# A change to a kernel

A Trainium2 kernel in Tile for eight cores. Each change is traced through the code before it is run; then its result is given, and at the end why.

## The inputs

From the reference program:

~~~python
D_MODEL = 1024
BATCH = 1
SEQ = 512
DEPTH = 2
N_MEM = 256
EPS = 1e-6
POOL_WINDOWS = (2, 4, 8, 16)
POOL_MAX_W = max(POOL_WINDOWS)
POOL_GROUPS = len(POOL_WINDOWS)
POOL_WIDTH = D_MODEL // 2
POOL_GROUP_DIM = POOL_WIDTH // POOL_GROUPS
SGU_WIDTH = D_MODEL // 2
SGU_GROUPS = 4
SGU_GROUP_DIM = SGU_WIDTH // SGU_GROUPS
SGU_CHUNK = 128
EVEN_IN = POOL_WIDTH + 2 * SGU_WIDTH
DIL_HEADS = 8
DIL_HEAD_DIM = 64
DIL_WIDTH = DIL_HEADS * DIL_HEAD_DIM
DIL_PAIRS = ((128, 1), (512, 4), (2048, 16))
DIL_BLOCK = 128
ROPE_THETA = 500000.0
ROPE_DIM = DIL_HEAD_DIM // 4
RET_HEADS = 4
RET_HEAD_DIM = 128
RET_WIDTH = RET_HEADS * RET_HEAD_DIM
RET_CHUNK = 128
RET_THETA = 10000.0
ODD_SIZES = (DIL_WIDTH, DIL_WIDTH, DIL_WIDTH, RET_WIDTH, RET_WIDTH, RET_WIDTH, RET_WIDTH)
ODD_IN = sum(ODD_SIZES)
XATTN_HEADS = 4
XATTN_HEAD_DIM = D_MODEL // XATTN_HEADS
D_FF = -(-8 * D_MODEL // (3 * 256)) * 256
N_EVEN = (DEPTH + 1) // 2
N_ODD = DEPTH // 2
_drawn_inputs = setup_float32
def setup_float32(seed: int = 0) -> dict:
    key = jax.random.key(0)
    ks = iter(jax.random.split(key, 32))
    f32 = jnp.float32
    def normal(shape, fan_in):
        return jax.random.normal(next(ks), shape, f32) * (fan_in ** -0.5)
    def gain(shape):
        return 1.0 + 0.02 * jax.random.normal(next(ks), shape, f32)
    return {
        "x": jax.random.normal(next(ks), (BATCH, SEQ, D_MODEL), f32),
        "mem": jax.random.normal(next(ks), (BATCH, N_MEM, D_MODEL), f32),
        "even_mix_norm": gain((N_EVEN, D_MODEL)),
        "even_w_in": normal((N_EVEN, D_MODEL, EVEN_IN), D_MODEL),
        "pool_w": normal((N_EVEN, POOL_GROUPS, POOL_GROUP_DIM, POOL_GROUP_DIM), POOL_GROUP_DIM),
        "pool_scale": gain((N_EVEN, POOL_WIDTH)),
        "sgu_norm": gain((N_EVEN, SGU_WIDTH)),
        "sgu_w": normal((N_EVEN, SGU_GROUPS, SGU_CHUNK, SGU_CHUNK), SGU_CHUNK),
        "sgu_b": gain((N_EVEN, SGU_GROUPS, SGU_CHUNK)),
        "even_w_out": normal((N_EVEN, POOL_WIDTH + SGU_WIDTH, D_MODEL), POOL_WIDTH + SGU_WIDTH),
        "odd_mix_norm": gain((N_ODD, D_MODEL)),
        "odd_w_in": normal((N_ODD, D_MODEL, ODD_IN), D_MODEL),
        "odd_w_out": normal((N_ODD, DIL_WIDTH + RET_WIDTH, D_MODEL), DIL_WIDTH + RET_WIDTH),
        "xattn_norm": gain((DEPTH, D_MODEL)),
        "mem_norm": gain((DEPTH, D_MODEL)),
        "xattn_wq": normal((DEPTH, D_MODEL, D_MODEL), D_MODEL),
        "xattn_wkv": normal((DEPTH, D_MODEL, 2 * D_MODEL), D_MODEL),
        "xattn_wo": normal((DEPTH, D_MODEL, D_MODEL), D_MODEL),
        "ffn_norm": gain((DEPTH, D_MODEL)),
        "ffn_w_gate_up": normal((DEPTH, D_MODEL, 2 * D_FF), D_MODEL),
        "ffn_w_down": normal((DEPTH, D_FF, D_MODEL), D_FF),
        "final_norm": gain((D_MODEL,)),
    }
def setup_float32(seed=0):
    import zlib
    import numpy as np
    out = dict(_drawn_inputs(seed))
    spreads = {}
    factors = {'even_mix_norm': 3.057,
     'pool_scale': 4.463,
     'sgu_norm': 8.0,
     'sgu_b': 6.559,
     'odd_mix_norm': 4.555,
     'xattn_norm': 8.0,
     'mem_norm': 8.0,
     'ffn_norm': 3.24,
     'final_norm': 2.754}
    for name, (base, spread) in spreads.items():
        noise = np.random.default_rng([zlib.crc32(name.encode()), seed]).standard_normal(out[name].shape)
        drawn = base * np.exp(spread * noise) if base else spread * noise
        out[name] = __import__('jax').numpy.asarray(drawn.astype(out[name].dtype))
    for name, factor in factors.items():
        out[name] = (out[name] * factor).astype(out[name].dtype)
    return out
def setup_inputs():
    return {k: jnp.asarray(v).astype(jnp.bfloat16) for k, v in setup_float32(0).items()}
~~~

## The kernel

This version passes the check below. Parts that the changes do not touch are left out, as marked.

~~~python
import numpy as np
import concourse.bass as bass
from concourse import mybir
from concourse.replica_groups import PhysicalAddress, get_dma_mask_from_physical, logical_to_physical_core_id
F16, BF, F32 = mybir.dt.float16, mybir.dt.bfloat16, mybir.dt.float32
ACT = mybir.ActivationFunctionType
ALU = mybir.AluOpType
AX = mybir.AxisListType
RG = [list(range(8))]
EPS = 1e-6
DFF, HID = 2816, 352
HC = [(0, 128), (128, 128), (256, 96)]
PIECES = [(0, 4), (4, 6), (6, 7), (7, 8)]
GPS = [(0, 2), (2, 4), (4, 8)]
LNEXP = "natural_log_exp_and_others"
SILU = "silu_and_others"
def input_shard_spec():
    return {"ffn_w_down": (None, ("core_a", "core_b", "hbm"), None)}
def _tables():
    t = {}
    pb = np.zeros((8, 128, 3, 256), np.float32)
    for r in range(8):
# ... lines 23 to 37 left out
    C = np.ones((64, 512)); S = np.zeros((64, 512))
# ... lines 39 to 46 left out
    C = np.concatenate([np.cos(ang), np.cos(ang)]); S = np.concatenate([-np.sin(ang), np.sin(ang)])
# ... lines 48 to 53 left out
    D = []
# ... lines 55 to 68 left out
def kernel(tc, ins, outs):
    nc = tc.nc
    V, A, G, T, SP = nc.vector, nc.scalar, nc.gpsimd, nc.tensor, nc.sync
    out = outs[0]
    tabs = {k: nc.inline_tensor(np.ascontiguousarray(v), name=f"tab_{k}") for k, v in _tables().items()}
    pid = nc.sync.partition_id()
# ... lines 75 to 77 left out
    def after(b, dep):
        tc.add_manual_dep(b.ins, dep.ins.name, mybir.DependencyInfo(mybir.DependencyClass.Sync, mybir.DependencyReason.DATA), reason="throttle")
    ET = mybir.EngineType
# ... lines 81 to 89 left out
    ):
        def ps(shape, dt=F32, nm="ps"):
            return pp.tile(shape, dt, name=nm, tag="ps")
        def psq(shape, dt=F32, nm="pq"):
            return pq.tile(shape, dt, name=nm, tag="pq")
        def xchg(parts):
            with tc.collective(replica_groups=RG, shared_outs=[d for _, d, _, _ in parts], sems=len(parts)) as cc:
                for sem, (kind, d, s, pat) in zip(cc.sems, parts):
                    inc = cc.remote_dma_broadcast_einops(d, s, remote_sem=sem, **{kind: pat})
                    cc.wait_inc(sem, inc, acquire=[d])
        wz = cp.tile([128, 512], F16, name="wz")
        V.memset(wz[:], 0.0)
        scr = cp.tile([128, 8], F32, name="scr")
        def warm(n):
            pz = pw.tile([128, 512], F32, name="pw", tag="pw")
            for _ in range(n):
                T.matmul(pz[:], wz[:, 0:128], wz[:], start=True, stop=True)
        x = ins["x"]
        xb = ap.tile([128, 2, 1024], BF, name="xb", tag="hs")
        for a in range(2):
            SP.dma_start(out=xb[:, a, :], in_=x[0, bass.ds(half * 256 + a * 128, 128), :])
        I16t = cp.tile([128, 128], F16, name="I16t"); A.dma_start(out=I16t[:], in_=tabs["ident"][:, :])
        I16 = I16t[:]
        w0 = ins["even_w_in"][0]
        wv0 = ap.tile([128, 8, 512], BF, name="wv0", tag="big")
        gn0 = cp.tile([8, 128], BF, name="gn0")
        A.dma_start(out=gn0[:], in_=ins["even_mix_norm"][:, :].flatten().rearrange("(k p) -> k p", p=128))
        gn = cp.tile([64, 128], BF, name="gn")
# ... lines 118 to 120 left out
        SP.dma_start(out=wv0[:, 0:4, :], in_=w0[0:512, 1024:1536].rearrange("(k p) n -> p k n", p=128))
        xh = ap.tile([16, 1024], BF, name="xh", tag="xh")
        SP.dma_start(out=xh[:], in_=x[0, bass.ds((half * 256 + 496) % 512, 16), :])
        SP.dma_start(out=wv0[:, 4:8, :], in_=w0[512:1024, 1024:1536].rearrange("(k p) n -> p k n", p=128))
        cmask = cp.tile([128, 128], F16, name="cmask")
        SP.dma_start(out=cmask[:], in_=tabs["cmask"][:, :])
        wau = ap.tile([128, 8, 2, 128], BF, name="wau", tag="wau")
        for j in range(2):
            SP.dma_start(out=wau[:, :, j, :], in_=w0[:, bass.ds(head * 128 + j * 512, 128)].rearrange("(k p) n -> p k n", p=128))
        pband = cp.tile([128, 3, 256], F16, name="pband")
        SP.dma_start(out=pband[:], in_=tabs["pband"][bass.ds(pid, 1), :, :, :].rearrange("a p b n -> (a p) b n"))
        sgw = cp.tile([128, 128], BF, name="sgw")
        G.dma_start(out=sgw[:], in_=ins["sgu_w"][0, bass.ds(ghead, 1), :, :].rearrange("g t s -> (g t) s"))
        sgn = cp.tile([128, 128], BF, name="sgn")
        G.dma_start(out=sgn[:], in_=ins["sgu_norm"][0:1, bass.ds(ghead * 128, 128)].broadcast_to([128, 128]))
        rows = cp.tile([1, 2, 128], BF, name="rows")
        G.dma_start(out=rows[:, 0, :], in_=ins["sgu_b"][0, bass.ds(ghead, 1), :])
        G.dma_start(out=rows[:, 1, :], in_=ins["pool_scale"][0:1, bass.ds(ghead * 128, 128)])
        poolw = cp.tile([128, 128], BF, name="poolw")
        G.dma_start(out=poolw[:], in_=ins["pool_w"][0, bass.ds(ghead, 1), :, :].rearrange("g c d -> (g c) d"))
        mem = ap.tile([128, 2, 1024], BF, name="mem", tag="hax")
        def load_xw(l):
            wk = wp.tile([128, 8, 256], BF, name=f"wk{l}", tag="wk")
            wv = wp.tile([128, 8, 256], BF, name=f"wv{l}", tag="wv")
            wq = wp.tile([128, 8, 256], BF, name=f"wq{l}", tag="wq")
            wo = wp.tile([128, 2, 1024], BF, name=f"wo{l}", tag="wo")
            kv = ins["xattn_wkv"][l]
            return (wk, wv, wq, wo), [
                lambda: SP.dma_start(out=wk[:], in_=kv[:, bass.ds(head * 256, 256)].rearrange("(k p) n -> p k n", p=128)),
                lambda: SP.dma_start(out=wq[:], in_=ins["xattn_wq"][l, :, bass.ds(head * 256, 256)].rearrange("(k p) n -> p k n", p=128)),
                lambda: SP.dma_start(out=wv[:], in_=kv[:, bass.ds(head * 256 + 1024, 256)].rearrange("(k p) n -> p k n", p=128)),
                lambda: SP.dma_start(out=wo[:], in_=ins["xattn_wo"][l, bass.ds(head * 256, 256), :].rearrange("(d p) n -> p d n", p=128))]
        def load_ffn(l):
            gu = wp.tile([128, 8, 2, HID], BF, name=f"gu{l}", tag="gu")
            dn = wp.tile([128, 3, 1024], BF, name=f"dn{l}", tag="dn")
            d = []
            for i in range(2):
                for j in range(2):
                    d.append(lambda i=i, j=j: SP.dma_start(out=gu[:, i * 4:i * 4 + 4, j, :], in_=ins["ffn_w_gate_up"][l, i * 512:(i + 1) * 512, bass.ds(pid * HID + j * DFF, HID)].rearrange("(k p) n -> p k n", p=128)))
            d.append(lambda: SP.dma_start(out=dn[:, 0:2, :], in_=ins["ffn_w_down"][l, 0:256, :].rearrange("(a p) n -> p a n", p=128)))
            d.append(lambda: SP.dma_start(out=dn[0:96, 2, :], in_=ins["ffn_w_down"][l, 256:352, :]))
            return (gu, dn), d
        def run(ds, dep=None):
            for d in ds:
                b = d()
                if dep is not None:
                    after(b, dep)
        xw0, xw0d = load_xw(0)
        run(xw0d[0:1])
        wout0 = wp.tile([128, 2, 1024], BF, name="wout0")
        for j in range(2):
            SP.dma_start(out=wout0[:, j, :], in_=ins["even_w_out"][0, bass.ds(head * 128 + j * 512, 128), :])
        xo = ap.tile([64, 1024], BF, name="xo", tag="xo")
# ... lines 174 to 177 left out
        lnc = cp.tile([128, 512], F32, name="lnc")
        dec = cp.tile([128, 512], F16, name="dec")
# ... lines 180 to 182 left out
        ones = cp.tile([128, 128], BF, name="ones")
        V.memset(ones[:], 1.0 / 1024)
        one1 = cp.tile([1, 1], F32, name="one1")
        V.memset(one1[:], 1.0)
        epsc = cp.tile([128, 1], F32, name="epsc")
        V.memset(epsc[:], EPS)
        mhalf = cp.tile([128, 4], F32, name="mhalf")
        V.memset(mhalf[:], -0.5)
        ss = ap.tile([128, 8], F32, name="ss")
# ... lines 192 to 194 left out
        ibf = cp.tile([128, 128], BF, name="ibf")
        V.tensor_copy(ibf[:], I16)
        If = cp.tile([128, 128], F32, name="If")
        V.tensor_copy(If[:], I16)
        gf = cp.tile([128, 9, 8], F32, name="gf")
        pt = psq([128, 8], BF)
        T.transpose(pt[:], gn0[:], ibf[0:8, 0:8])
        V.tensor_copy(gf[:, 0, :], pt[:])
        gx = cp.tile([128, 2, 8], F32, name="gx")
        def rsqrt(dst, src, scale):
            n = src.shape[0]
            A.activation(dst, src, ACT.Ln, bias=epsc[0:n, :], scale=scale)
            A.activation(dst, dst, ACT.Exp, scale=-0.5)
        junk = tp.tile([128, 1024], BF, name="junk", tag="junk", bufs=1)
        junkv = tp.tile([128, 512], BF, name="junkv", tag="junkv", bufs=1)
        junkm = ap.tile([128, 1024], BF, name="junkm", tag="nat")
        rstd = ap.tile([128, 8], F32, name="rstd")
        def pool_rstd(sl, n):
            G.tensor_scalar(rstd[:, sl], ss[:, sl], 1.0 / n, EPS, ALU.mult, ALU.add)
            G.tensor_tensor(rstd[:, sl], rstd[:, sl], mhalf[:, 0:sl.stop - sl.start], ALU.pow)
        def evac_gain(dst, src, gi, n):
            V.tensor_tensor(dst, src, gf[:, gi, :].unsqueeze(2).broadcast_to([128, 8, n]), ALU.mult)
        xT = ap.tile([128, 8, 272], F16, name="xT", tag="rcv")
        vps = [ps([128, 512], nm=f"vp{b}") for b in range(2)]
        def vproj(b, ks):
            for k in ks:
                T.matmul(vps[b][:], xT[:, k, b * 128:(b + 1) * 128], wv0[:, k, :], start=k == 0, stop=k == 7)
# ... lines 222 to 235 left out
        for b in range(2):
            vg = ap.tile([128, 512], F32, name=f"vg{b}", tag=f"vg{b}")
# ... lines 238 to 242 left out
        an = ap.tile([128, 3, 128], F16, name="an")
        un = ap.tile([128, 2, 128], F32, name="un")
# ... lines 245 to 261 left out
        pt = psq([128, 64], BF)
# ... lines 263 to 265 left out
        wsT = ap.tile([128, 128], F16, name="wsT")
        pt = psq([128, 128], BF)
# ... lines 268 to 272 left out
        cols = cp.tile([128, 2], F32, name="cols")
# ... lines 274 to 279 left out
        dT = ap.tile([128, 256], F16, name="dT")
        V.tensor_copy(dT[:], dps[:])
        mxp = ps([128, 2, 128], nm="mxp")
        for b in range(2):
            vn = ap.tile([128, 128], F16, name=f"vn{b}")
# ... lines 285 to 289 left out
        hid0 = ap.tile([128, 2, 256], F16, name="hid0")
        mns = [ap.tile([128, 1024], F16, name=f"mn{a}", tag=("ra", "nat")[a]) for a in range(2)]
# ... lines 292 to 294 left out
        pt = ps([128, 2, 128], F16, nm="ybp")
        for b in range(2):
            yb = ap.tile([128, 128], F16, name=f"yb{b}")
# ... lines 298 to 300 left out
        def mem_T(a):
            pt = psq([128, 8, 128], F16, nm="memp")
            for k in range(8):
                T.transpose(pt[:, k, :], mns[a][:, k * 128:(k + 1) * 128], I16)
            return pt
        def partials(lhs, rhs, evac):
            snd = ap.tile([128, 2, 8, 4, 32], F16, name="psnd", tag="hs")
            rcv = ap.tile([128, 2, 8, 4, 32], F16, name="prcv", tag="prcv")
# ... lines 309 to 317 left out
            return rcv, mm
        def gained(hg, hN, gi, i):
            sl = slice(i * 4, i * 4 + 4)
            V.tensor_tensor(hg[:, sl, :], hN[:, sl, :], gf[:, gi, sl].unsqueeze(2).broadcast_to([128, 4, 64]), ALU.mult)
        def send_half(hs, hN, i):
            hv = hN[:, i * 4:i * 4 + 4, :].rearrange("p k (h t) -> p h k t", h=2)
            hs4 = hs[:, i].rearrange("p (h j) k t -> p h j k t", h=2)
            V.tensor_copy(hs4[:, :, 0], hv)
            V.tensor_copy(hs4[:, :, 1], hs4[:, :, 0])
            V.tensor_copy(hs4[:, :, 2], hs4[:, :, 0])
            A.copy(hs4[:, :, 3], hs4[:, :, 0])
        def add_partials(rcv, hT, gi):
            hN = ap.tile([128, 8, 64], F32, name="hN", tag="hT", bufs=2)
            src = ap.tile([128, 8, 64], F16, name="hg", tag="hg")
            for i in range(2):
                add_half(hN, hT, sum_partials(rcv, i), i)
                gained(src, hN, gi, i)
            return hN, src
        def sum_partials(rcv, i):
            op = ps([128, 2, 4, 32], nm="psum_o")
            for hf in range(2):
                for r in range(4):
                    T.matmul(op[:, hf, :, :], I16, rcv[:, i, hf * 4 + r, :, :].rearrange("p c t -> p (c t)"), start=r == 0, stop=r == 3)
            return op
        def add_half(hN, hT, op, i):
            V.tensor_tensor(hN[:, i * 4:i * 4 + 4, :].rearrange("p c (h t) -> p c h t", h=2),
                            hT[:, i * 4:i * 4 + 4, :].rearrange("p c (h t) -> p c h t", h=2),
                            op[:].rearrange("p h c t -> p c h t"), ALU.add)
        def rms_sq(hT):
            sq = tp.tile([128, 8, 64], BF, name="sq", tag="sq", bufs=1)
            for i in range(2):
                A.activation(sq[:, i * 4:i * 4 + 4, :], hT[:, i * 4:i * 4 + 4, :], ACT.Square)
            return sq
        def rms_mm(sq, bank=None):
            mp = bank() if bank else psq([128, 64], nm="mp")
            for k in range(8):
                T.matmul(mp if bank else mp[:], ones[:], sq[:, k, :], start=k == 0, stop=k == 7)
            return mp
        def mem_k(l, xw, kT, d, ds):
            kp = ps([128, 256], nm="kp")
            for k in range(8):
                mm = T.matmul(kp[:], xw[0][:, k, d * 128:(d + 1) * 128], memT[l][:, k, :], start=k == 0, stop=k == 7)
                if d == 0 and k == 0:
                    run(ds, mm)
            A.copy(kT[:, d, :], kp[:])
            return kT
        def mem_v(l, xw, mid):
            t = ap.tile([128, 2, 256], F16, name="vT", tag="vT")
            for d in range(2):
                kp = ps([128, 256], nm="kp")
                for k in range(8):
                    T.matmul(kp[:], xw[1][:, k, d * 128:(d + 1) * 128], memT[l][:, k, :], start=k == 0, stop=k == 7)
                if d:
                    mid()
                V.tensor_copy(t[:, d, :], kp[:])
            return t
        def mem_qT(wq, ds):
            pts = []
            for d in range(2):
                pt = ps([128, 8, 128], BF, nm="wqp")
                for k in range(8):
                    mm = T.transpose(pt[:, k, :], wq[:, k, d * 128:(d + 1) * 128], ibf[:])
                    if d == 0 and k == 0:
                        run(ds, mm)
                pts.append(pt)
            return pts
        def mem_m(l, kT, wqT):
            M = ap.tile([128, 8, 256], F16, name="M", tag="M", bufs=1)
            for q in range(4):
# ... lines 387 to 391 left out
                if q % 2:
                    V.tensor_tensor(M[:, q * 2:q * 2 + 2, :], mp[:], gx[:, l, q * 2:q * 2 + 2].unsqueeze(2).broadcast_to([128, 2, 256]), ALU.mult)
                else:
                    for i in range(2):
                        A.activation(M[:, q * 2 + i, :], mp[:, i, :], ACT.Copy, scale=gx[:, l, q * 2 + i:q * 2 + i + 1])
            return M, mm
        def mem_n(l, xw, vT):
            wo = xw[3]
            N = ap.tile([128, 2, 1024], F16, name="N", tag="N", bufs=1)
            for ch in range(2):
                for kc in range(2):
                    np_ = ps([128, 512], nm="npz")
                    for d in range(2):
                        T.matmul(np_[:], vT[:, d, kc * 128:(kc + 1) * 128], wo[:, d, ch * 512:(ch + 1) * 512], start=d == 0, stop=d == 1)
                    (V.tensor_copy if kc else A.copy)(N[:, kc, ch * 512:(ch + 1) * 512], np_[:])
            return N
        def xattn_send(sq, hs):
            ha = ap.tile([128, 2, 4, 8, 32], F16, name="hax", tag="hax")
            mp = rms_mm(sq, lambda: pw.tile([128, 512], F32, name="pw", tag="pw")[:, 0:64])
            rs = ap.tile([128, 2, 4, 32], F32, name="rsx", tag="rsx")
            rtmp = tp.tile([128, 64], F32, name="rtmp")
            A.activation(rtmp[:], mp, ACT.Ln, bias=epsc[:])
            A.activation(rs[:], rtmp[:].rearrange("p (h t) -> p h t", h=2).unsqueeze(2).broadcast_to([128, 2, 4, 32]), ACT.Exp, scale=-0.5)
            ra = ap.tile([128, 8, 32], F32, name="rax", tag="rax")
            xchg([("rearrange", ha[:, i], hs[:, i], "R p S k t -> S p k R t") for i in range(2)] + [
                  ("rearrange", ra[:], rs[:].rearrange("p h j t -> p (h j) t"), "R p S t -> S p R t")])
            return ha, ra
        def xattn_scores(ha, ra, M):
            sp_ = [ps([128, 256], nm=f"sp{b}") for b in range(2)]
            ms, mm = [], None
            rcs_ = tp.tile([128, 2], F32, name="rcs_")
            for b in range(2):
                V.tensor_tensor_reduce(junkv[:, b * 128:b * 128 + 128], ra[:, b * 4:b * 4 + 4, :].rearrange("p r t -> p (r t)"), If[:], 1.0, 0.0, ALU.mult, ALU.add, rcs_[:, b:b + 1])
            for i in range(2):
                for b in range(2):
# ... lines 427 to 429 left out
            for b in range(2):
                m = tp.tile([128, 1], F32, name="xm")
                V.tensor_reduce(m[:], sp_[b][:], AX.X, ALU.max, negate=True)
                ms.append(m)
            for b in range(2):
                V.tensor_tensor(ms[b][:], ms[b][:], rcs_[:, b:b + 1], ALU.mult)
            return sp_, ms, rcs_, mm
        def xattn_exp(sp_, ms, rcs_):
            Pns = []
            for b in range(2):
                P = tp.tile([128, 256], F16, name="P", tag="P")
                l_ = tp.tile([128, 1], F32, name="xl")
                A.activation(P[:], sp_[b][:], ACT.Exp, bias=ms[b][:], scale=rcs_[:, b:b + 1], accum_out=l_[:])
                V.reciprocal(l_[:], l_[:])
                Pn = tp.tile([128, 256], F16, name="Pn", tag="Pn")
                V.tensor_scalar(Pn[:], P[:], l_[:], None, ALU.mult)
                Pns.append(Pn)
            return Pns
        def xattn_probs(Pns):
            PT = ap.tile([128, 2, 256], F16, name="PT", tag="PT")
            pt = psq([128, 2, 256], F16)
            for b in range(2):
                for kc in range(2):
                    T.transpose(pt[:, kc, b * 128:(b + 1) * 128], Pns[b][:, kc * 128:(kc + 1) * 128], I16)
            for kc in range(2):
                (V.tensor_copy if kc else A.copy)(PT[:, kc, :], pt[:, kc, :])
            return PT
        def gather(hT, hg):
            mp = rms_mm(rms_sq(hT))
            rs = ap.tile([128, 64], F32, name="rsg", tag="rsg")
            rsqrt(rs[:], mp[:], 1.0)
            ha = ap.tile([128, 8, 512], F16, name="ha", tag="ha")
            ra = ap.tile([128, 512], F32, name="ra", tag="ra")
            hgv = hg[:].rearrange("p k (h t) -> p (k h) t", h=2)
            parts = [("repeat", ha[:, k0:k1, :].rearrange("p k (h r t) -> p (k h) r t", h=2, r=8), hgv[:, k0 * 2:k1 * 2, :], "R p c t -> S p c R t") for k0, k1 in GPS]
            parts.append(("repeat", ra[:].rearrange("p (h r t) -> p h r t", h=2, r=8), rs[:].rearrange("p (h t) -> p h t", h=2), "R p c t -> S p c R t"))
            xchg(parts)
            return ha, ra
        def ffn(l, hT, hg, w, gates, gi, fill):
            gu, dn = w
            ha, ra = gather(hT, hg)
            A.preload_act_table_set(SILU)
            fill.get("ag", lambda: warm(3))()
            aT = ap.tile([128, 3, 512], F16, name="ffa", tag="ffa")
            pzs = []
            def mms(c, j, ks):
                o, n = HC[c]
                for k in ks:
                    mm = T.matmul(pzs[c][j][0:n, :], gu[:, k, j, o:o + n], ha[:, k, :], start=k == 0, stop=k == 7)
                    run(gates.get((c, j, k), ()), mm)
            def act(c):
                n = HC[c][1]
                pz = pzs[c]
                g1 = tp.tile([128, 512], F32, name="g1")
                V.tensor_tensor(g1[0:n, :], pz[0][0:n, :], ra[0:n, :], ALU.mult)
                g2 = tp.tile([128, 512], F16, name="g2")
                A.activation(g2[0:n, :], g1[0:n, :], ACT.Silu)
                u1 = tp.tile([128, 512], F16, name="u1")
                V.tensor_tensor(u1[0:n, :], pz[1][0:n, :], ra[0:n, :], ALU.mult)
                V.tensor_tensor(aT[0:n, c, :], g2[0:n, :], u1[0:n, :], ALU.mult)
            for c in range(2):
                pzs.append([ps([128, 512], nm="pg"), ps([128, 512], nm="pu")])
            for k0, k1 in GPS[:-1]:
                for c in range(2):
# ... lines 494 to 496 left out
            for c in range(2):
                for j in range(2):
                    mms(c, j, hi)
                act(c)
            pzs.append([ps([128, 512], nm="pg"), ps([128, 512], nm="pu")])
            for j in range(2):
                mms(2, j, range(8))
            act(2)
            A.preload_act_table_set(LNEXP)
            snd = ap.tile([128, 4096], F16, name="snd", tag="ha")
            rcv = ap.tile([128, 4096], F16, name="rcv", tag="rcv")
            def piece(t, c0, c1):
                return t[:, c0 * 512:c1 * 512].rearrange("p (s c n) -> p s c n", s=8, c=c1 - c0)
            def slot(c):
                c0, c1 = next(p for p in PIECES if p[0] <= c < p[1])
                return piece(snd, c0, c1)[:, :, c - c0, :].rearrange("p s (h t) -> p s h t", h=2)
            for ch in range(2):
                pds = [ps([128, 512], nm="pd") for _ in range(4)]
                ks = [(c, k) for k0 in ((0, 1), (2,)) for c in range(4) for k in k0] if ch == 0 else [(c, k) for c in range(4) for k in range(3)]
                for c, k in ks:
                    n = HC[k][1]
                    T.matmul(pds[c][:], dn[0:n, k, (ch * 4 + c) * 128:(ch * 4 + c + 1) * 128], aT[0:n, k, :], start=k == 0, stop=k == 2)
                    if k == 2:
                        (A.copy if c % 2 else V.tensor_copy)(slot(ch * 4 + c), pds[c][:].rearrange("p (h s t) -> p s h t", h=2, s=8))
            xchg([("rearrange", piece(rcv, c0, c1), piece(snd, c0, c1), "R p S c t -> S p R c t") for c0, c1 in PIECES])
            hN = ap.tile([128, 8, 64], F32, name="hN", tag="hT", bufs=2)
            hg = ap.tile([128, 8, 64], F16, name="hg", tag="hg") if gi < 8 else ap.tile([128, 8, 64], F32, name="hf", tag="vg0")
            for q, (c0, c1) in enumerate(PIECES):
                fill.get(q, lambda: 0)()
                op = ps([128, c1 - c0, 64], nm="fsum")
                for r in range(8):
                    T.matmul(op[:], I16, piece(rcv, c0, c1)[:, r], start=r == 0, stop=r == 7)
                V.tensor_tensor(hN[:, c0:c1, :], hT[:, c0:c1, :], op[:], ALU.add)
                V.tensor_tensor(hg[:, c0:c1, :], hN[:, c0:c1, :], gf[:, gi, c0:c1].unsqueeze(2).broadcast_to([128, c1 - c0, 64]), ALU.mult)
            return hN, hg
        w1 = ins["odd_w_in"][0]
        win1 = ap.tile([128, 8, 640], BF, name="win1", tag="big")
        def wl(o, n, start):
            return lambda: SP.dma_start(out=win1[:, :, o:o + n], in_=w1[:, bass.ds(start, n)].rearrange("(k p) n -> p k n", p=128))
        hd = pid // 2
        w1d = [wl(0, 64, pid * 64), wl(64, 64, pid * 64 + 512), wl(128, 128, hd * 128 + 1536), wl(256, 128, hd * 128 + 2048),
               wl(384, 64, pid * 64 + 1024), wl(448, 64, pid * 64 + 3072), wl(512, 64, pid * 64 + 2560),
               wl(576, 64, hd * 128 + 2560 + (1 - pid % 2) * 64)]
        perm = cp.tile([128, 256], F16, name="perm")
        dcs = cp.tile([128, 1024], F16, name="dcs")
        rcs = cp.tile([128, 1024], F16, name="rcs")
        t1d = [lambda: SP.dma_start(out=perm[:], in_=tabs["perm"][:, :]), lambda: SP.dma_start(out=dcs[:], in_=tabs["dcs"][:, :]),
               lambda: SP.dma_start(out=rcs[:], in_=tabs["rcs"][:, :])]
        wout1 = wp.tile([128, 8, 1024], BF, name="wout1")
        wo1d = [lambda q=q, j=j: SP.dma_start(out=wout1[j * 64:(j + 1) * 64, q * 2:q * 2 + 2, :],
                                              in_=ins["odd_w_out"][0, j * 512 + q * 128:j * 512 + q * 128 + 128, :].rearrange("(r p) n -> p r n", p=64))
                for q in range(4) for j in range(2)]
        wkv1 = ap.tile([128, 8, 2, 128], BF, name="wkv1", tag="wau")
        wq1 = ap.tile([128, 1024], BF, name="wq1", tag="vg1")
        woc = ap.tile([128, 8, 128], BF, name="woc", tag="vg0")
        x1d = [lambda j=j: SP.dma_start(out=wkv1[:, :, j, :], in_=ins["xattn_wkv"][1, :, bass.ds(pid * 128 + j * 1024, 128)].rearrange("(k p) n -> p k n", p=128)) for j in range(2)]
        x1d += [lambda: SP.dma_start(out=wq1[:], in_=ins["xattn_wq"][1, bass.ds(pid * 128, 128), :]),
                lambda: SP.dma_start(out=woc[:], in_=ins["xattn_wo"][1, :, bass.ds(pid * 128, 128)].rearrange("(k p) n -> p k n", p=128))]
        kvm = ap.tile([128, 2, 256], F16, name="kvm", tag="kT")
        kva = [ap.tile([128, 8, 256], F16, name=f"kva{j}", tag=t) for j, t in enumerate(("M", "N"))]
        Mm = ap.tile([128, 4, 256], F16, name="Mm", tag="xo")
        Nm = ap.tile([128, 8, 128], F16, name="Nm", tag="xh")
        Ma = [wp.tile([128, 8, 256], F16, name=f"Ma{h}", tag=t) for h, t in enumerate(("wk", "wv", "wq", "wo"))]
        Na = [ap.tile([128, 8, 2, 128], F16, name=f"Na{h}", tag=t) for h, t in enumerate(("hs", "hax", "prcv", "hs2"))]
        def x1_kv(j):
            kp = ps([128, 256], nm="kp")
            for k in range(8):
                T.matmul(kp[:], wkv1[:, k, j, :], memT[1][:, k, :], start=k == 0, stop=k == 7)
            A.copy(kvm[:, j, :], kp[:])
        wqT1 = ap.tile([128, 8, 128], BF, name="wqT1", tag="wqT")
        def x1_q():
            pt = ps([128, 8, 128], BF, nm="wqp")
            for k in range(8):
                T.transpose(pt[:, k, :], wq1[:, k * 128:(k + 1) * 128], ibf[:])
            V.tensor_copy(wqT1[:], pt[:])
        def x1_kvx():
            xchg([("repeat", kva[j][:], kvm[:, j, :], "R p n -> S p R n") for j in range(2)])
        def x1_m():
            for i in range(2):
                mp = ps([128, 2, 256], nm="mpz")
                for hh in range(2):
                    h = i * 2 + hh
                    for d in range(2):
                        T.matmul(mp[:, hh, :], wqT1[:, h * 2 + d, :], kva[0][:, h * 2 + d, :], start=d == 0, stop=d == 1)
                if i:
                    A.activation(Mm[:, 2:4, :], mp[:], ACT.Copy, scale=1.0 / 16)
                else:
                    V.tensor_scalar(Mm[:, 0:2, :], mp[:], 1.0 / 16, None, ALU.mult)
        def x1_n():
            for i in range(2):
                np_ = ps([128, 2, 2, 128], nm="npz")
                for hh in range(2):
                    h = i * 2 + hh
                    for kc in range(2):
                        for d in range(2):
                            T.matmul(np_[:, hh, kc, :], kva[1][:, h * 2 + d, kc * 128:(kc + 1) * 128], woc[:, h * 2 + d, :], start=d == 0, stop=d == 1)
                (A.copy if i else V.tensor_copy)(Nm[:, i * 4:i * 4 + 4, :], np_[:].rearrange("p a b n -> p (a b) n"))
        def x1_mnx():
            xchg([("repeat", Ma[h][:], Mm[:, h, :], "R p n -> S p R n") for h in range(4)] + [
                  ("repeat", Na[h][:].rearrange("p c b n -> p c (b n)"), Nm[:, 2 * h:2 * h + 2, :].rearrange("p b n -> p (b n)"), "R p n -> S p R n") for h in range(4)])
        def xattn_local(hT, h16, gi):
            sq = rms_sq(hT)
            sp_ = [ps([128, 256], nm=f"S{i}") for i in range(2)]
            mm = None
            r1 = ap.tile([128, 1], F32, name="r1")
            def scores(h, ks):
                for k in ks:
                    T.matmul(sp_[h // 2][h % 2 * 64:h % 2 * 64 + 64, :], h16[:, k, :], Ma[h][:, k, :], start=k == 0, stop=k == 7)
            for h in range(4):
                scores(h, range(4))
            rp = psq([128, 1], nm="rp")
            for j in range(2):
                for k in range(8):
                    T.matmul(rp[j * 64:j * 64 + 64, :], sq[:, k, :], ones[:, 0:1], start=k == 0, stop=k == 7)
            rsqrt(r1[:], rp[:], 1.0)
            PT = ap.tile([128, 2, 2, 128], F16, name="PT1", tag="PT")
            for h in range(4):
                scores(h, range(4, 8))
            ops = [ps([128, 4, 64], nm="xo") for _ in range(2)]
            for op in ops:
                T.matmul(op[:].rearrange("p c t -> p (c t)"), wz[:, 0:128], wz[:, 0:256], start=True, stop=False)
            warm(2)
            Ps, ms = [], []
            for i in range(2):
                m = tp.tile([128, 1], F32, name="xm1", tag="xm")
                V.tensor_reduce(m[:], sp_[i][:], AX.X, ALU.max, negate=True)
                V.tensor_tensor(m[:], m[:], r1[:], ALU.mult)
                P = tp.tile([128, 256], F16, name="P1", tag="P")
                l_ = tp.tile([128, 1], F32, name="xl1", tag="xl")
                A.activation(P[:], sp_[i][:], ACT.Exp, bias=m[:], scale=r1[:], accum_out=l_[:])
                Ps.append((P, l_))
            for i in range(2):
                P, l_ = Ps[i]
                V.reciprocal(l_[:], l_[:])
                Pn = tp.tile([128, 256], F16, name="Pn1", tag="Pn")
                V.tensor_scalar(Pn[:], P[:], l_[:], None, ALU.mult)
                pt = psq([128, 2, 128], F16, nm="xpt")
                for kc in range(2):
                    T.transpose(pt[:, kc, :], Pn[:, kc * 128:(kc + 1) * 128], I16)
                (V.tensor_copy if i else A.copy)(PT[:, i], pt[:])
            for i in range(2):
                hks = range(i * 4, i * 4 + 4)
                for hk, c in [(hk, c) for cg in range(2) for c in range(cg * 4, cg * 4 + 4) for hk in hks] if i else [(hk, c) for hk in hks for c in range(8)]:
                    h, kc = hk // 2, hk % 2
                    T.matmul(ops[c // 4][:, c % 4, :], Na[h][:, c, kc, :], PT[:, i, kc, h % 2 * 64:h % 2 * 64 + 64], start=False, stop=hk == 7 and c % 4 == 3)
            hN = ap.tile([128, 8, 64], F32, name="hN", tag="hT", bufs=2)
            hg = ap.tile([128, 8, 64], F16, name="hg", tag="hg")
            for i in range(2):
                V.tensor_tensor(hN[:, i * 4:i * 4 + 4, :], hT[:, i * 4:i * 4 + 4, :], ops[i][:], ALU.add)
                gained(hg, hN, gi, i)
            return hN, hg
        f1, f1d = load_ffn(1)
        hT = ap.tile([128, 8, 64], F32, name="hT0", tag="hT", bufs=2)
        memT = [ap.tile([128, 8, 256], F16, name=f"memT{l}") for l in range(2)]
        mpts = [mem_T(0)]
        evac_gain(memT[0][:, :, 0:128], mpts[0][:], 4, 128)
        rcv, mm = partials(lambda k, c: wout0[:, k, c * 128:(c + 1) * 128], hid0, (A.copy, V.tensor_copy))
        A.preload_act_table_set(LNEXP)
        mpts.append(mem_T(1))
        pto = ps([128, 8, 64], BF, nm="pto")
        for k in range(8):
            T.transpose(pto[:, k, :], xo[:, k * 128:(k + 1) * 128], ibf[0:64, 0:64])
        evac_gain(memT[0][:, :, 128:256], mpts[1][:], 4, 128)
        A.copy(hT[:], pto[:])
        wqps = mem_qT(xw0[2], f0d[0:1])
        hN = ap.tile([128, 8, 64], F32, name="hN", tag="hT", bufs=2)
        hx = ap.tile([128, 2, 8, 4, 32], F16, name="hs", tag="hs2")
        sq = tp.tile([128, 8, 64], BF, name="sq", tag="sq", bufs=1)
        ops = [sum_partials(rcv, i) for i in range(2)]
        wqT = ap.tile([128, 2, 1024], BF, name="wqT", tag="wqT")
        kT = ap.tile([128, 2, 256], F16, name="kT", tag="kT")
        for i in range(2):
            add_half(hN, hT, ops[i], i)
            send_half(hx, hN, i)
            A.activation(sq[:, i * 4:i * 4 + 4, :], hN[:, i * 4:i * 4 + 4, :], ACT.Square)
            V.tensor_copy(wqT[:, i, :], wqps[i][:].rearrange("p k n -> p (k n)"))
            kT = mem_k(0, xw0, kT, i, t1d[0:2] + wo1d[0:2])
        hT = hN
        ha, ra = xattn_send(sq, hx)
        def mem_gain(b):
            evac_gain(memT[1][:, :, b * 128:(b + 1) * 128], mpts[b][:], 5, 128)
# ... lines 678 to 680 left out
        mem_gain(1)
        sc = xattn_scores(ha, ra, M)
        run(f0d[1:4] + x1d[1:3] + ld[0:1], sc[3])
        Pn = []
        vT = mem_v(0, xw0, lambda: Pn.extend(xattn_exp(*sc[:3])))
        PT = xattn_probs(Pn)
        N = mem_n(0, xw0, vT)
        rcv, mm = partials(lambda k, c: N[:, k, c * 128:(c + 1) * 128], PT, (A.copy, V.tensor_copy))
        run(ld[1:2], mm)
        x1_kv(0)
        hT, hg = add_partials(rcv, hT, 6)
        gates = {(0, 0, 0): f0d[4:6], (0, 1, 0): x1d[3:4], (1, 0, 0): w1d[0:2], (0, 0, 2): w1d[2:4], (1, 0, 2): w1d[4:6],
                 (0, 0, 4): w1d[6:8] + t1d[2:3]}
        hT, hg = ffn(0, hT, hg, f0, gates, 1, {"ag": lambda: (x1_kv(1), x1_q(), x1_kvx()), 0: x1_m})
        ha, ra = gather(hT, hg)
# ... lines 696 to 698 left out
        def zt(c, ks):
            for k in ks:
                mm = T.matmul(pzs[c][:], win1[:, k, c * 128:(c + 1) * 128], ha[:, k, :], start=k == 0, stop=k == 7)
            return mm
        rcol = ap.tile([128, 4], F32, name="rcol")
        def evac_raw(c):
            rw = ap.tile([128, 512], F16, name=f"raw{c}", tag=f"raw{c}")
            if c:
                A.copy(rw[:], pzs[c][:])
            else:
                V.tensor_tensor(rw[:], pzs[c][:], ra[:], ALU.mult)
            raw[c] = rw
        def rotate(c):
            p2 = ps([128, 512], nm="prw")
            T.matmul(p2[:], perm[:, 0:128] if c == 0 else perm[:, 128:256], raw[c][:], start=True, stop=True)
            t1 = ap.tile([128, 512], F16, name=f"rt1{c}", tag=f"rt1{c}")
            V.tensor_tensor(t1[:], raw[c][:], cs[c][:, 0:512], ALU.mult)
            t2 = tp.tile([128, 512], F16, name="rt2", tag="rt2")
            V.tensor_tensor(t2[:], p2[:], cs[c][:, 512:1024], ALU.mult)
            o = ap.tile([128, 512], F16, name=f"rot{c}")
            V.tensor_tensor(o[:], t1[:], t2[:], ALU.add)
            rot[c] = o
        nat = ap.tile([128, 4, 256], F16, name="nat", tag="nat")
        def natural(b):
            pz = ps([128, 256], nm="pzn")
            for k in range(8):
                T.matmul(pz[:], ha[:, k, b * 128:(b + 1) * 128], win1[:, k, 384:640], start=k == 0, stop=k == 7)
            A.activation(nat[:, b, :], pz[:], ACT.Copy, scale=rcol[:, b:b + 1])
        for ks in [range(*g) for g in GPS[:-1]]:
            for c in (0, 1):
# ... lines 729 to 736 left out
        for b in range(4):
            V.tensor_tensor_reduce(junkv[:, b * 128:b * 128 + 128], ra[:, b * 128:(b + 1) * 128], If[:], 1.0, 0.0, ALU.mult, ALU.add, rcol[:, b:b + 1])
        zt(2, range(4))
        rotate(1)
        pk = ps([64, 512], nm="pk")
        T.matmul(pk[:], I16[:, 64:128], rot[0][:], start=True, stop=True)
        kc = ap.tile([64, 512], F16, name="kc")
        A.copy(kc[:], pk[:])
# ... lines 745 to 748 left out
        ls, Ps, AT, PTs = ap.tile([128, 4], F32, name="ls"), {}, [], {}
        sg = ap.tile([128, 4, 64], F32, name="rsg_")
        def dil_scores(ib):
            w = (ib + 1) * 128
            sp_ = ps([128, 512], nm="ds")
            mm = T.matmul(sp_[:, 0:w], rot[0][0:64, ib * 128:ib * 128 + 128], kc[:, 0:w], start=True, stop=True)
            sb = tp.tile([128, 512], F32, name="dsb", tag="g1")
            m = tp.tile([128, 1], F32, name="dm", tag="dm", bufs=4)
            V.tensor_tensor_reduce(sb[:, 0:w], sp_[:, 0:w], lnc[:, 512 - w:512], -0.125, 3.0e38, ALU.add, ALU.min, m[:])
            P = ap.tile([128, 512], F16, name=f"dP{ib}", tag=f"raw{(ib + 1) % 4}")
            A.activation(P[:, 0:w], sb[:, 0:w], ACT.Exp, bias=m[:], scale=-1.0, accum_out=ls[:, ib:ib + 1])
            Ps[ib] = P
            return mm
        def ret_scores(jb):
            n = 512 - jb * 128
            sp_ = ps([128, 512], nm="rs")
            T.matmul(sp_[:, 0:n], rot[2][:, jb * 128:(jb + 1) * 128], rot[1][:, jb * 128:512], start=True, stop=True)
            at = ap.tile([128, 512], F16, name=f"AT{jb}")
            V.scalar_tensor_tensor(at[:, 0:n], sp_[:, 0:n], rcol[:, jb:jb + 1], dec[:, 0:n], ALU.mult, ALU.mult)
            AT.append(at)
        def dil_T(ib):
            pt = psq([128, 4, 128], F16)
            for jb in range(ib + 1):
                T.transpose(pt[:, jb, :], Ps[ib][:, jb * 128:(jb + 1) * 128], I16)
            PT = ap.tile([128, 4, 128], F16, name=f"dPT{ib}", tag=f"rt1{(ib + 1) % 4}")
            A.copy(PT[:, 0:ib + 1, :], pt[:, 0:ib + 1, :])
            PTs[ib] = PT
        def dil_y(ib):
            for jb in range(ib + 1):
                T.matmul(yc[:, ib, :], PTs[ib][:, jb, :], nat[:, jb, 0:64], start=jb == 0, stop=jb == ib)
# ... lines 779 to 788 left out
        thc = ap.tile([128, 4, 64], F32, name="rth")
        yrs = [ps([128, 2, 128], nm="yr0")]
        st = ap.tile([128, 4, 6], F32, name="bst")
        mv = ap.tile([128, 4, 2], F32, name="bmv")
        rs4 = ap.tile([128, 4], F32, name="rs4")
        rsq = ap.tile([128, 4], F32, name="rsq")
        V.tensor_tensor(rsq[:], rcol[:], rcol[:], ALU.mult)
        yn = ap.tile([128, 4, 2, 64], F16, name="yn")
        ysnd = ap.tile([128, 8, 2, 32], F16, name="ysnd")
        def ret_y(ib):
            for jb in range(ib + 1):
                o = (ib - jb) * 128
                T.matmul(yrs[ib // 2][:, ib % 2, :], AT[jb][:, o:o + 128], nat[:, jb, 128:256], start=jb == 0, stop=jb == ib)
        def ret_n(ib):
            V.bn_stats(st[:, ib, :], yrs[ib // 2][:, ib % 2, :])
            V.bn_aggr(mv[:, ib, :], st[:, ib, :])
# ... lines 805 to 808 left out
        dil_scores(0)
        V.tensor_scalar(thc[:], nat[:, :, 64:128], -80.0, None, ALU.max)
        ret_scores(3)
        yrs.append(ps([128, 2, 128], nm="yr1"))
        yc = ps([128, 4, 64], nm="yc")
        A.activation(thc[:], thc[:], ACT.Exp, scale=-1.0)
        dil_T(3)
        A.activation(thc[:], thc[:], ACT.Ln, bias=1.0)
        dil_T(2)
        ret_y(2)
        ret_y(3)
        A.activation(thc[:], thc[:], ACT.Exp, scale=-1.0)
        ret_n(2)
        ret_n(3)
        V.tensor_tensor(rs4[:], mv[:, :, 1], rsq[:], ALU.mult)
        A.activation(rs4[:], rs4[:], ACT.Ln, bias=epsc[:])
        A.activation(rs4[:], rs4[:], ACT.Exp, scale=-0.5)
        dil_T(1)
        dil_T(0)
        V.reciprocal(ls[:], ls[:])
        warm(2)
        V.tensor_tensor(sg[:], nat[:, :, 64:128], thc[:], ALU.mult)
        V.tensor_tensor(rs4[:], rs4[:], rcol[:], ALU.mult)
        for ib in (0, 1, 2, 3):
            dil_y(ib)
        warm(3)
        V.tensor_tensor(sg[:], sg[:], rs4[:].unsqueeze(2).broadcast_to([128, 4, 64]), ALU.mult)
        pts = []
        for ib in range(4):
            i = ib // 2
            A.activation(yn[:, ib, 0, :], yc[:, ib, :], ACT.Copy, scale=ls[:, ib:ib + 1])
            V.scalar_tensor_tensor(yn[:, ib, 1, :], yrs[i][:, ib % 2, 0:64], mv[:, ib, 0:1], sg[:, ib, :], ALU.subtract, ALU.mult)
            if ib % 2 == 0:
                pts.append(psq([128, 2, 128], F16, nm="ynp"))
            T.transpose(pts[i][:, ib % 2, :], yn[:, ib, :, :].rearrange("p a b -> p (a b)"), I16)
        for i in range(2):
            (V.tensor_copy if i else A.copy)(ysnd[:, :, i, :], pts[i][:].rearrange("p b (s t) -> p (b s) t", s=4))
        yrc = ap.tile([128, 8, 64], F16, name="yrc")
        xchg([("rearrange", yrc[:], ysnd[:].rearrange("p s h t -> p s (h t)"), "R p S t -> S p R t")])
        h16 = ap.tile([128, 8, 64], F16, name="h16", tag="hg")
        hN = ap.tile([128, 8, 64], F32, name="hN", tag="hT", bufs=2)
        warm(4)
        for i in range(2):
            op = ps([128, 4, 64], nm="op")
            for c in range(4):
                for k in range(8):
                    mm = T.matmul(op[:, c, :], wout1[:, k, (i * 4 + c) * 128:(i * 4 + c + 1) * 128], yrc[:, k, :], start=k == 0, stop=k == 7)
            if i == 0:
                run(f1d, mm)
            V.tensor_tensor(hN[:, i * 4:i * 4 + 4, :], hT[:, i * 4:i * 4 + 4, :], op[:], ALU.add)
            gained(h16, hN, 3, i)
        hT, hg = xattn_local(hN, h16, 7)
        hT, hf = ffn(1, hT, hg, f1, {}, 8, {})
        sq = rms_sq(hT)
        rp = psq([64, 1], nm="rp")
        fps = []
        for i in range(2):
            pt = ps([64, 512], nm="fin")
            for k in range(4):
                T.transpose(pt[:, k * 128:(k + 1) * 128], hf[:, i * 4 + k, :], If[:])
            fps.append(pt)
        for k in range(8):
            T.matmul(rp[:], sq[:, k, :], ones[:, 0:1], start=k == 0, stop=k == 7)
        rsf = ap.tile([64, 1], F32, name="rsf")
        rsqrt(rsf[:], rp[:], 1.0)
        fo = ap.tile([64, 2, 512], BF, name="fo", tag="xo")
        A.activation(fo[:, 0, :], fps[0][:], ACT.Copy, scale=rsf[:])
        V.tensor_scalar(fo[:, 1, :], fps[1][:], rsf[:], None, ALU.mult)
        fa = wout1[0:64].rearrange("p r (i n) -> p i r n", i=2)
        with tc.collective(replica_groups=RG, shared_outs=[wout1[:]], sems=2) as cc:
            for arm in tc.SwitchCoreId([ET.Pool]):
                base = arm.logical - arm.logical % 8
                phys = [logical_to_physical_core_id(base + r, arm.node_id_4) for r in range(8)]
                masks = [get_dma_mask_from_physical(p, phys[0]) for p in phys]
                dst = PhysicalAddress.from_phys(phys[0], node_id=arm.node_id_4)
                rank = arm.logical % 8
                if not rank:
                    cc.wait_entry_barrier(synchronizes=[wout1[:]])
                for i in range(2):
                    if rank:
                        cc.remote_dma(fa[:, i, rank, :], fo[:, i, :], remote_sem=cc.sems[i], pid=dst.pnc, routing_id=dst.rid, dma_engine_mask=masks[rank])
                    else:
                        cc.wait_inc(cc.sems[i], sum(bin(m).count("1") for m in masks[1:]), acquire=[fa[:, i]])
        for i in range(2):
            for j in range(2):
                (SP if j else A).dma_start(out=out[0, j * 256 + 32:(j + 1) * 256, i * 512:(i + 1) * 512].rearrange("(r p) n -> p r n", p=32), in_=fa[j * 32:(j + 1) * 32, i, 1:8, :])
        for j in range(2):
            (SP if j else A).dma_start(out=out[0, j * 256:j * 256 + 32, :].rearrange("p (i n) -> p i n", i=2), in_=fo[j * 32:(j + 1) * 32])
~~~

## The check

Each version is built for the chip and then run in the instruction-level simulator with its race detector on. The run must end, and the outputs must be finite and agree with the reference within bounds. A version can fail by a data race, a semaphore race, a deadlock, NaN or inf, wrong values, a read of memory that it has not written, or a refusal by the build. The simulator fills memory that was never written with NaN and refuses most reads of bytes that still belong to an earlier tile. Tile gives a tile its slot at its first write; tiles of one tag take their slots in the order in which the code first writes them, while other ready work may be reordered; a deadlock over slots is found when the kernel is built. The race detector takes semaphore waits and drains, with what follows from them, as order. Queue order serves between TensorE's matmuls and transposes, except in the row-tile case below; on another engine it does not order a compute instruction's write after an earlier compute instruction's read, whatever the distance. It also counts as data races, when nothing orders them, two engines on one PSUM bank and 32-partition quadrant, reads included; two matmuls from different row tiles of one tiling mode into one bank and quadrant; and two Pool instructions in which different Q7 cores both read or both write the same 16 partitions, the cores being counted from each operand's start partition. A wait on an engine's compute instruction covers its earlier compute instructions. Most reads of SBUF or PSUM bytes last written under another tensor's name are refused, padding included.

## Change 1, to the kernel above

~~~diff
--- before.py
+++ after.py
@@ -520,13 +520,16 @@
                         (A.copy if c % 2 else V.tensor_copy)(slot(ch * 4 + c), pds[c][:].rearrange("p (h s t) -> p s h t", h=2, s=8))
             xchg([("rearrange", piece(rcv, c0, c1), piece(snd, c0, c1), "R p S c t -> S p R c t") for c0, c1 in PIECES])
             hN = ap.tile([128, 8, 64], F32, name="hN", tag="hT", bufs=2)
-            hg = ap.tile([128, 8, 64], F16, name="hg", tag="hg") if gi < 8 else ap.tile([128, 8, 64], F32, name="hf", tag="vg0")
+            hg = ap.tile([128, 8, 64], F16, name="hg", tag="hg") if gi < 8 else None
             for q, (c0, c1) in enumerate(PIECES):
                 fill.get(q, lambda: 0)()
                 op = ps([128, c1 - c0, 64], nm="fsum")
                 for r in range(8):
                     T.matmul(op[:], I16, piece(rcv, c0, c1)[:, r], start=r == 0, stop=r == 7)
                 V.tensor_tensor(hN[:, c0:c1, :], hT[:, c0:c1, :], op[:], ALU.add)
+                if gi == 8:
+                    final(q, hN)
+                    continue
                 V.tensor_tensor(hg[:, c0:c1, :], hN[:, c0:c1, :], gf[:, gi, c0:c1].unsqueeze(2).broadcast_to([128, c1 - c0, 64]), ALU.mult)
             return hN, hg
         w1 = ins["odd_w_in"][0]
@@ -857,24 +860,35 @@
                 run(f1d, mm)
             V.tensor_tensor(hN[:, i * 4:i * 4 + 4, :], hT[:, i * 4:i * 4 + 4, :], op[:], ALU.add)
             gained(h16, hN, 3, i)
+        dg = ap.tile([128, 8, 128], F32, name="dg", tag="big")
+        for c in range(8):
+            G.tensor_scalar(dg[:, c, :], If[:], gf[:, 8, c:c + 1], None, ALU.mult)
         hT, hg = xattn_local(hN, h16, 7)
-        hT, hf = ffn(1, hT, hg, f1, {}, 8, {})
-        sq = rms_sq(hT)
-        rp = psq([64, 1], nm="rp")
-        fps = []
-        for i in range(2):
-            pt = ps([64, 512], nm="fin")
-            for k in range(4):
-                T.transpose(pt[:, k * 128:(k + 1) * 128], hf[:, i * 4 + k, :], If[:])
-            fps.append(pt)
-        for k in range(8):
-            T.matmul(rp[:], sq[:, k, :], ones[:, 0:1], start=k == 0, stop=k == 7)
-        rsf = ap.tile([64, 1], F32, name="rsf")
+        fin = []
+        sqf = tp.tile([128, 8, 64], BF, name="sq", tag="sq", bufs=1)
+        def transposed(hN, q):
+            for c in range(*PIECES[q]):
+                o = c // 4 * 64
+                T.matmul(fin[0][o:o + 64, c % 4 * 128:c % 4 * 128 + 128], hN[:, c, :], dg[:, c, :], start=True, stop=True)
+        def final(q, hN):
+            c0, c1 = PIECES[q]
+            A.activation(sqf[:, c0:c1, :], hN[:, c0:c1, :], ACT.Square)
+            if q == 0:
+                fin.append(ps([128, 512], nm="fin"))
+            else:
+                transposed(hN, q - 1)
+        hT, _ = ffn(1, hT, hg, f1, {}, 8, {"ag": lambda: warm(3)})
+        rp = psq([128, 1], nm="rp")
+        for j in range(2):
+            for k in range(8):
+                T.matmul(rp[j * 64:j * 64 + 64, :], sqf[:, k, :], ones[:, 0:1], start=k == 0, stop=k == 7)
+        transposed(hT, 3)
+        rsf = ap.tile([128, 1], F32, name="rsf")
         rsqrt(rsf[:], rp[:], 1.0)
-        fo = ap.tile([64, 2, 512], BF, name="fo", tag="xo")
-        A.activation(fo[:, 0, :], fps[0][:], ACT.Copy, scale=rsf[:])
-        V.tensor_scalar(fo[:, 1, :], fps[1][:], rsf[:], None, ALU.mult)
-        fa = wout1[0:64].rearrange("p r (i n) -> p i r n", i=2)
+        fo = ap.tile([128, 512], BF, name="fo", tag="xo")
+        A.activation(fo[:, 0:256], fin[0][:, 0:256], ACT.Copy, scale=rsf[:])
+        V.tensor_scalar(fo[:, 256:512], fin[0][:, 256:512], rsf[:], None, ALU.mult)
+        fa = wout1[:, :, 0:512]
         with tc.collective(replica_groups=RG, shared_outs=[wout1[:]], sems=2) as cc:
             for arm in tc.SwitchCoreId([ET.Pool]):
                 base = arm.logical - arm.logical % 8
@@ -885,12 +899,18 @@
                 if not rank:
                     cc.wait_entry_barrier(synchronizes=[wout1[:]])
                 for i in range(2):
+                    sl = slice(i * 64, i * 64 + 64)
                     if rank:
-                        cc.remote_dma(fa[:, i, rank, :], fo[:, i, :], remote_sem=cc.sems[i], pid=dst.pnc, routing_id=dst.rid, dma_engine_mask=masks[rank])
+                        cc.remote_dma(fa[sl, rank, :], fo[sl, :], remote_sem=cc.sems[i], pid=dst.pnc, routing_id=dst.rid, dma_engine_mask=masks[rank])
                     else:
-                        cc.wait_inc(cc.sems[i], sum(bin(m).count("1") for m in masks[1:]), acquire=[fa[:, i]])
+                        cc.wait_inc(cc.sems[i], sum(bin(m).count("1") for m in masks[1:]), acquire=[fa[sl]])
+        def rows_of(i, j):
+            return out[0, j * 256:(j + 1) * 256, i * 512:(i + 1) * 512].rearrange("(r p) n -> p r n", p=32)
         for i in range(2):
             for j in range(2):
-                (SP if j else A).dma_start(out=out[0, j * 256 + 32:(j + 1) * 256, i * 512:(i + 1) * 512].rearrange("(r p) n -> p r n", p=32), in_=fa[j * 32:(j + 1) * 32, i, 1:8, :])
-        for j in range(2):
-            (SP if j else A).dma_start(out=out[0, j * 256:j * 256 + 32, :].rearrange("p (i n) -> p i n", i=2), in_=fo[j * 32:(j + 1) * 32])
+                o = i * 64 + j * 32
+                (SP if j else A).dma_start(out=rows_of(i, j)[:, 0, :], in_=fo[o:o + 32, :])
+        for i in range(2):
+            for j in range(2):
+                o = i * 64 + j * 32
+                (SP if j else A).dma_start(out=rows_of(i, j)[:, 1:8, :], in_=fa[o:o + 32, 1:8, :])
~~~

### Trace

1. Hunks in order.
 - (a) `ffn`: `hg` becomes `None` at `gi == 8`. The tile `hf` (tag `vg0`) goes, and each piece calls `final(q, hN)` and skips the gain multiply.
 - (b) New SBUF tile `dg` [128,8,128] F32, tag `big`, written by eight Pool `tensor_scalar`s.
 - (c) `rms_sq(hT)` and the eight fp32 transposes go. New are `sqf` (tag `sq`, bufs=1), one PSUM tile `fin` [128,512] F32 (tag `ps`), `transposed`, `final`, and a 128-row `rp` and `rsf`.
 - (d) `fo` becomes [128,512] BF and `fa` becomes `wout1[:, :, 0:512]`.
 - (e) Remote DMAs and waits slice partitions by `sl`.
 - (f) Output DMAs go through `rows_of`; the `fo` ones are issued first.

2. Names in (a) and (c). `ffn(0, ..., 1, ...)` has `gi` 1, so `final` is not looked up there. `final`, `fin` and `sqf` are bound before `ffn(1, ...)`. The caller takes `hT, _`, so `None` is never indexed. The `"ag"` entry given, `lambda: warm(3)`, equals the default in `fill.get("ag", lambda: warm(3))`. Nothing breaks at trace level.

3. Does `sqf` deadlock against `gather`? `sqf` is created before `ffn(1)`, yet `ffn` runs `rms_mm(rms_sq(hT))`, which creates another tile of tag `sq` with bufs=1. The slot comes at first write. In code order the first writes are `xattn_local`'s `sq`, `gather`'s `sq`, then `sqf` at `A.activation(sqf[:, c0:c1, :], ...)` with q=0. `gather`'s `sq` is last read by the eight matmuls of `rms_mm`, which depend on nothing from `sqf`. The slot therefore comes free, and the early `tile()` call does no harm.

4. `final` by hand, with `PIECES` (0,4),(4,6),(6,7),(7,8).
 - q=0: `fsum` for 0..3, V writes `hN[:,0:4]`, A squares 0:4, and `fin` is created unwritten.
 - q=1: `fsum` for 4,5, V adds, A squares 4:6, `transposed(hN, 0)` runs c=0..3 with o=0, columns 0,128,256,384.
 - q=2: `transposed(hN, 1)`, c=4,5, o=64, columns 0,128.
 - q=3: `transposed(hN, 2)`, c=6, o=64, column 256.
 - After `ffn`: `transposed(hT, 3)`, c=7, o=64, column 384. Here `hT` is the returned `hN`.

 All of `fin` is written: two 64-row halves of four 128-column blocks. All eight chunks of `sqf` are written before `rp` reads them.

5. Slots of tag `ps`. The pool's size is in left-out lines. `fin` is first written after q=1's `fsum`. It stays live while the `fsum` of q=2 and q=3 come and go, each released by V's add, which waits for nothing in `fin`. Elsewhere four `pd` tiles are live together, more than this tail needs. No cycle forms.

6. Is the product the old value? `lhsT` is `hN[:, c, :]` [128,64] and `rhs` is `dg[:, c, :]` [128,128], both F32 in SBUF. Pool puts `If` times `gf[:, 8, c]` per partition in `dg`, a diagonal. Then `fin[o+t, c%4*128+n]` = `hN[n,c,t]*gf[n,8,c]`, the old `hf` transposed. Both operands are finite, so the off-diagonal zeros add nothing. `gf[:, 8, :]` is filled in left-out lines, but the old code read the same index for this gain.

7. Written bits in `fin`. Every matmul has `start=True, stop=True`. The Trainium skill says on its PSUM page that `first_mm` clears bits, not data, over the bank and the written quadrants. No group spans two instructions, so c=1 clearing c=0's bits loses nothing. The upper half sits in quadrants 2 and 3. Every matmul here has K=128, one row tile with only the column tile changing, so the row-tile collision does not arise. The start partition 64 with M=64 is also used by `sp_[h // 2][h % 2 * 64:...]`, there with F16. An fp32 matmul at column tile 64 is the less common form; the Trainium skill states no bar on it, naming only float32r as forcing `col_grp`. Legality there is likely, though not shown by a line.

8. Do A and V collide on `fin`? `A.activation(fo[:, 0:256], fin[0][:, 0:256], ...)` and `V.tensor_scalar(fo[:, 256:512], fin[0][:, 256:512], ...)` read one bank and the same quadrants. The PSUM page counts read against read as a collision. Tile orders any same-bank pair of two engines within one tensor, and both name the one tile `fin`. The new sharing costs overlap, not correctness. PE's last write is ordered before both by the data dependency.

9. `dg` on tag `big`. Size is 8·128·4 = 4096 bytes against 10240 for `win1`, so the slot does not grow. `win1` is last read by `zt` and `natural`, long before. Pool operands are all in SBUF, F32, the scalar a [128,1] column. Every operand starts at partition 0, so each Q7 core keeps its own 16 partitions. The eight outputs are disjoint.

10. `rp` [128,1]: for j=0 and j=1, eight matmuls into partitions 0..63 and 64..127. The groups are sequential and in different quadrants, so the second `start` clears nothing of the first. Both halves hold the mean square of the same 64 tokens. `rsqrt` takes n=128, and `epsc` has 128 rows. `rsf` row i·64+t then matches `fin` row i·64+t.

11. `fo`: 1024 bytes in tag `xo`, whose earlier tiles take 2048. Every byte is written before it is sent, by A's and V's column halves.

12. Remote part. For i=0, `sl` is 0..63; for i=1, 64..127. Source `fo[sl, :]` and destination `fa[sl, rank, :]` are both [64,512], the shape the old transfer had, with the same masks. The expected `sum(bin(m).count("1") for m in masks[1:])` needs no change, and semaphore i still belongs to one half. `acquire=[fa[sl]]` covers the rows and columns written under semaphore i. The destination is still inside `wout1`, which the entry barrier synchronizes. The last local readers of `wout1` are the `op` matmuls.

13. Output. `rows_of(i, j)` is [32,8,512]: p, r, n for row j·256+r·32+p and columns i·512+n. `fo` row i·64+j·32+p is token p of half j, channels i·512+n, hence rank 0's row r=0. Slots 1..7 come from `fa[o:o+32, 1:8, :]`, [32,7,512] on both sides. For (1,1), o=96 and rows 96..127 fall under `sems[1]`. The eight writes are disjoint and cover 512 by 1024. On other ranks `fa` holds `wout1` weights, which `wo1d` wrote fully on all 128 partitions, so nothing unwritten is read.

14. Weighing. No certain fault appears. The riskiest new access is the pair of reads of `fin` by A and V; Tile's same-bank ordering within `fin` closes it. The early `sqf` closes by slot-at-first-write. What remains open is builder acceptance of the fp32 column-tiled matmul, and the unseen pool size. The forecast is that the version should build, finish and agree with the reference.

Verdict before the run: it passes the check (chance of passing: 83 in 100).

### Result

The version passed the check.

## Why change 1 passed

A near version deadlocked:

~~~text
concourse.bass_interp.DeadlockException: Deadlock detected!
Tile ra_1615 (needed by I-1616, InstRemoteDMABroadcastHostgenTriggerAnt from kernel.py::96) is waiting for a slot of tag 'ra' (without tag= or offset=, a tile's tag is its name) of pool 'act' (bufs=1); all of that tag's slots are held by dg_1589.
If the tiles on a line above must be live at the same time, raise bufs= for their tag or give some of them another tag.
Core 0, ins I-1618, InstRemoteDMABroadcastHostgenTriggerAnt from kernel.py::98 deadlocked waiting for instruction I-1616, InstRemoteDMABroadcastHostgenTriggerAnt from kernel.py::96 to complete in instruction I-1618
[cut]
~~~

From that version to this one:

~~~diff
--- before.py
+++ after.py
@@ -861,9 +861,9 @@
             V.tensor_tensor(hN[:, i * 4:i * 4 + 4, :], hT[:, i * 4:i * 4 + 4, :], op[:], ALU.add)
             gained(h16, hN, 3, i)
-        hT, hg = xattn_local(hN, h16, 7)
-        dg = ap.tile([128, 8, 128], F32, name="dg", tag="ra")
-        fin = []
+        dg = ap.tile([128, 8, 128], F32, name="dg", tag="big")
         for c in range(8):
             G.tensor_scalar(dg[:, c, :], If[:], gf[:, 8, c:c + 1], None, ALU.mult)
+        hT, hg = xattn_local(hN, h16, 7)
+        fin = []
         sqf = tp.tile([128, 8, 64], BF, name="sq", tag="sq", bufs=1)
         def transposed(hN, q):
~~~

The tightest place is the lifetime of `dg`. It is written before `ffn(1, ...)` and last read by `transposed(hT, 3)`, after that call has returned, so its slot stays taken across `gather` and both exchanges.

The line that keeps it right is `dg = ap.tile([128, 8, 128], F32, name="dg", tag="big")`. The printed code writes two other tiles of that tag, `wv0` and `win1`. Both have been read for the last time before this point, and no later tile takes `big`.

In the near version the tag was `ra`. `gather` makes its own `ra` under that tag, and the message gives the pool as `bufs=1`. `ra_1615`, needed by I-1616, waits for a slot held by `dg_1589`. The readers of `dg` are the matmuls in `transposed`. They need `hN`, which needs `rcv`, and that exchange sends products scaled by `ra`. So `dg` waits for `ra` and `ra` for `dg`.

The deciding rule comes from Tile's slot handling and the message: a tag's slot is given at first write and comes free only after the last access to its tile, here a read. The diff also moves the `G.tensor_scalar` loop ahead of `xattn_local`. That move without the new tag was not run; the message names only the tag. The near version never became a program. The pass says nothing of the chip.

The trace in hindsight. The forecast was right. Step 9 decided the place that mattered, but only by half: it showed that the earlier tenant `win1` is finished and that 4096 bytes fit within 10240. It did not say that no later tile takes `big`, nor that `dg` stays live through `gather`; that is where the near version failed. Recounted, two statements are false. Step 8 says that the data dependency orders PE's last write before both reads. That write, c=7, fills columns 384 to 511, which only V reads; before A's read of columns 0 to 255 it is ordered by Tile's same-bank ordering within `fin`. Step 7 says that only float32r is named as forcing `col_grp`; the page names fp8 DoubleRow beside it, which changes nothing here.

Step 5 rested on a pool size in left-out lines, and step 6 on a left-out fill of `gf`. Step 7 left the fp32 matmul at column tile 64 as likely. The result settles that the builder accepts it and that the `ps` slots suffice, in this build and simulator only.

To carry over. When a new tile borrows an existing tag that has one slot, check later tenants as well as earlier ones: if a later tile of that tag is first written after the new tile's first write and before its last read, and that read depends on it, the build deadlocks.
